# A change to a kernel

A Trainium2 kernel in raw Bass. Each change is traced through the code before it is run; then its result is given, and at the end why.

## The inputs

From the reference program:

~~~python
D_MODEL = 1024
BATCH = 1
SEQ = 512
DEPTH = 2
HEAD_DIM = 64
N_Q_HEADS = 8
N_KV_HEADS = 2
GQA_GROUP = N_Q_HEADS // N_KV_HEADS
ATTN_WIDTH = N_Q_HEADS * HEAD_DIM
KV_WIDTH = N_KV_HEADS * HEAD_DIM
N_CONV_GROUPS = 8
CONV_WIDTH = N_CONV_GROUPS * HEAD_DIM
MIX_WIDTH = ATTN_WIDTH + CONV_WIDTH
CONV_K = 3
WINDOW = 128
BLOCK = 128
D_FF = 2816
NORM_EPS = 1e-6
Q_END = ATTN_WIDTH
K_END = Q_END + KV_WIDTH
V_END = K_END + KV_WIDTH
CB_END = V_END + CONV_WIDTH
CC_END = CB_END + CONV_WIDTH
CH_END = CC_END + CONV_WIDTH
IN_WIDTH = CH_END
DEPTH_2 = 1
CONV_CH = D_MODEL // 2
CONV_WIDTH_2 = 31
MLA_HEADS = 8
QK_NOPE = D_MODEL // 16
QK_ROPE = D_MODEL // 32
V_DIM = D_MODEL // 16
Q_LORA = 3 * D_MODEL // 8
KV_LORA = D_MODEL // 4
N_BRANCH = 2
IN_COLS = 2 * CONV_CH + Q_LORA + KV_LORA + QK_ROPE + N_BRANCH * D_MODEL
MEM_LEN = 256
X_HEADS = 4
X_HEAD_DIM = D_MODEL // 8
D_FF_2 = 4 * D_MODEL
Q_BLOCK = 128
ROPE_THETA = 10000.0
EPS = 1e-6
_drawn_inputs = setup_inputs
def setup_inputs(seed=0):
    out = dict(first_inputs(seed))
    for name, value in second_inputs(seed + 1).items():
        if name != "x":
            out[name + "_2"] = value
    return out
def setup_inputs(seed=0):
    import zlib
    import numpy as np
    out = dict(_drawn_inputs(seed))
    spreads = {}
    factors = {'attn_sink': 4.452,
     'norm_mix_g_2': 6.8,
     'conv_b_2': 4.358,
     'conv_ln_g_2': 7.323,
     'conv_ln_b_2': 8.0,
     'q_norm_g_2': 8.0,
     'kv_norm_g_2': 8.0,
     'norm_xattn_g_2': 8.0,
     'norm_mem_g_2': 8.0,
     'norm_mlp_g_2': 10.12,
     'final_norm_g_2': 8.003}
    for name, (base, spread) in spreads.items():
        noise = np.random.default_rng([zlib.crc32(name.encode()), seed]).standard_normal(out[name].shape)
        drawn = base * np.exp(spread * noise) if base else spread * noise
        out[name] = __import__('jax').numpy.asarray(drawn.astype(out[name].dtype))
    for name, factor in factors.items():
        out[name] = (out[name] * factor).astype(out[name].dtype)
    return out
~~~

## The kernel

This version passes the check below. Parts that the changes do not touch are left out, as marked.

~~~python
from collections import namedtuple
from contextlib import ExitStack
import concourse.bass as bass
from concourse import mybir
P = 128
ALU = mybir.AluOpType
ACT = mybir.ActivationFunctionType
AX = mybir.AxisListType
F32 = mybir.dt.float32
F32R = mybir.dt.float32r
ds = bass.ds
RING = 4
AHEAD = 3
UNIT = 8 * P
LANDED = 64
MASKED = 1e30
def build(nc, t, out):
    S, D = t["x"].shape[1:]
    L, _, FF = t["ffn1_wg"].shape
    KC = D // P
# ... lines 21 to 27 left out
    CC = CW // P
# ... lines 29 to 37 left out
    QC, KVC = QL // P, KVL // P
# ... lines 39 to 45 left out
    FP = FF2 // P // 2
# ... lines 47 to 54 left out
    QT = S // 2
# ... lines 56 to 77 left out
    NETS = [net_of(nf) for nf in range(2 * L)]
    MPLAIN, MHT = 8, HT + 2
    MGROUPS = [(0, 6), (6, 12), (12, 18), (18, 24), (24, 2 * FP)]
    MFAST = (2 * FP - MPLAIN) // 2
# ... lines 82 to 84 left out
    MSIDES = {(w, i): MUNITS[2 * w + 1 + i] for w in range(-1, MFAST) for i in range(2) if w >= 0 or i}
    ctx = ExitStack()
    with ctx:
        def sem(name):
            return ctx.enter_context(nc.semaphore(name))
        LINE, ROW = 64, 512
# ... lines 91 to 94 left out
        def sb(name, cols, dt=F32, off=None, rows=P):
            if off is None:
                off = -(-at[0] // LINE) * LINE
                at[0] = off + cols * 4
            return nc.alloc_sbuf_tensor_at(name, [rows, cols], dt, offset=off)
        ident = sb("ident", P)
        ones = sb("ones", P)
        mask = sb("mask", P)
        st = sb("st", 4 * 8)
        st2 = sb("st2", 32)
        fin = sb("fin", 2 * TB)
        aligned(4 * S)
        x = sb("x", KC * S)
        X_AT = at[0]
        xhi = sb("xhi", KC * S, F32R)
        xlo = sb("xlo", KC * S, F32R)
        raw = sb("raw", RING * UNIT)
        whi = sb("whi", RING * UNIT, F32R)
        wlo = sb("wlo", RING * UNIT, F32R)
        P2_AT = at[0]
        inv = sb("inv", S)
        acc = sb("acc", S)
        sqt = sb("sqt", S)
        var = sb("var", S)
        inv6 = sb("inv6", S)
        tw = sb("tw", 4 * S, off=acc.manual_sbuf_range[0])
        acch = sb("acch", S, F32R, off=inv6.manual_sbuf_range[0])
# ... lines 122 to 124 left out
        identr = sb("identr", P, F32R)
# ... lines 126 to 128 left out
        cvec = sb("cvec", 3 * CC)
# ... lines 130 to 133 left out
        first_inv = sb("first_inv", S)
# ... lines 135 to 140 left out
        hid12l = sb("hid12l", S, F32R, off=first_inv.manual_sbuf_range[0])
        rows2 = dist[:, 0:P]
        rows3 = dist[:, P:2 * P]
        tmp = [sb(f"tmp{i}", S) for i in range(4)]
        hid13h = sb("hid13h", S, F32R, off=tmp[0].manual_sbuf_range[0])
        hid13l = sb("hid13l", S, F32R, off=tmp[2].manual_sbuf_range[0])
        aligned(ROW)
        region = at[0]
        hhi = sb("hhi", HT * S, F32R)
        at[0] += ROW // 2
        hlo = sb("hlo", HT * S, F32R)
        xsh = sb("xsh", 4 * 4 * QT, F32R)
        xsl = sb("xsl", 4 * 4 * QT, F32R)
        xg2 = sb("xg2", 2 * S, off=hhi.manual_sbuf_range[0] + (HT - 2) * S * 4)
        cwh = sb("cwh", 2 * S, F32R)
        xsum = sb("xsum", 4 * QT, off=hlo.manual_sbuf_range[0] + (HT - 2) * S * 4)
# ... lines 157 to 165 stand in the diff
        sq0 = sb("sq0", KC * S, off=top - KC * S * 4)
        at[0] = region
        yhi = sb("yhi", KC * S, F32R)
        ylo = sb("ylo", KC * S, F32R)
# ... lines 170 to 237 left out
        bank = [ctx.enter_context(nc.psum_tensor(f"bank{i}", [P, 512], F32)) for i in range(3)]
        psS = ctx.enter_context(nc.psum_tensor("psS", [P, 1024], F32))
        psT = ctx.enter_context(nc.psum_tensor("psT", [P, 1024], F32))
# ... lines 241 to 261 left out
        s_used = sem("weights_used")
# ... lines 263 to 281 left out
        s_gs = sem("gate_scaled")
# ... lines 283 to 386 left out
        m_r = sem("mlp_relu_done")
# ... lines 388 to 404 left out
        k_pe = sem("fast_product_done")
        k_sn = sem("fast_partial_copied")
        k_ev = sem("fast_quarter_evicted")
        s_out = [sem(f"out_written{i}") for i in range(2)]
        FFN_UNITS = [net.last_at + KC for net in NETS]
        ADDS = (len(NETS[0].groups) - 1) * KC
# ... lines 411 to 426 left out
        C_XO = C_X3 + len(ORDER3)
        C_MLP = C_XO + KC // 2
        WINDOWS_AT = MPLAIN + 1
        MLAST_AT = WINDOWS_AT + 4 * MFAST
        assert (C_MLP + WINDOWS_AT) % RING == 0
        SIDE_SLOTS = (2, 3)
        FIRST_G, FIRST_ADD = sum(net.fast for net in NETS), 2 * L * ADDS
# ... lines 434 to 467 left out
        def chunk(buf, c, lo=0, n=S):
            return buf[:, c * S + lo:c * S + lo + n]
# ... lines 470 to 491 left out
        def _(sp):
# ... lines 493 to 503 left out
            def ffn(c0, q0, l, nf, wg, wu, wd):
                net = NETS[nf]
                PLAIN, FAST, GROUPS, SIDES, LAST_AT = net.plain, net.fast, net.groups, net.sides, net.last_at
                def down_rows(u, grp, m):
                    load(c0 + u, q0, cols(wd, l, GROUPS[grp][0], GROUPS[grp][1], m * P))
                def side_rows(w, i):
# ... lines 510 to 516 left out
                    for grp, m in chunks:
                        ks = [k for g_, m_, k in unit if m_ == m]
                        k0 = GROUPS[grp][0] + ks[0]
# ... lines 520 to 641 left out
            def mlp_side_rows(w, i):
# ... lines 643 to 648 left out
                for j, (grp, m) in enumerate(chunks):
                    ks = [k for g_, m_, k in MSIDES[w, i] if (g_, m_) == (grp, m)]
                    k0 = MGROUPS[grp][0] + ks[0]
# ... lines 652 to 678 left out
        def _(pe):
            def unit(c, q, dest, tiles, rhs_hi, rhs_lo, start=True, stop=True, ready=None):
                pe.wait_ge(s_split, q + (c + 1 + RING))
                for k in range(tiles):
                    if ready is not None:
                        ready(k)
                    a, b_ = wcols(whi, c, k), wcols(wlo, c, k)
# ... lines 686 to 754 left out
            def ffn(c0, q0, N, nf, sum_at):
                fb = nf * FC
                net = NETS[nf]
                PLAIN, FAST, GROUPS, SIDES, LAST_AT, G0 = net.plain, net.fast, net.groups, net.sides, net.last_at, net.first_g
                tiles_in = net.tiles_in
                def pair(q, f, first):
                    for p in range(2):
# ... lines 762 to 766 left out
                        else:
                            if not first and p == 0:
                                pe.wait_ge(s_gs, f - 1)
# ... lines 770 to 775 left out
                            unit_by_terms(c + 1, q, b(up_b[p][:, :]), N, False)
                        else:
                            unit(c + 1, q, b(up_b[p][:, :]), KC, *xk())
                        if first and p == 0 and sum_at == 1:
# ... lines 780 to 797 stand in the diff
                            if grp or m >= 2:
                                pe.wait_ge(k_xa, nf * ADDS + grp * KC + m - 1)
                            elif m == 0:
                                pe.wait_ge(s_gs, fb + 2 * PLAIN)
# ... lines 802 to 804 left out
                        at_h, last = (GROUPS[grp][0] + k) % HT, k == tiles_in(grp) - 1
                        pe.matmul(dest, whi[:, a:a + P], chunk(hhi, at_h), start=k == 0, stop=False)
                        pe.matmul(dest, whi[:, a:a + P], chunk(hlo, at_h), start=False, stop=False)
                        mm = pe.matmul(dest, wlo[:, a:a + P], chunk(hhi, at_h), start=False, stop=last)
# ... lines 809 to 844 stand in the diff
                    n, f0 = tiles_in(-1), GROUPS[-1][0]
                    for k in range(k0, k1):
                        pe.matmul(down_b[m % 2], wcols(whi, c0 + LAST_AT + m, k), chunk(hhi, (f0 + k) % HT), start=k == 0, stop=False)
                        pe.matmul(down_b[m % 2], wcols(whi, c0 + LAST_AT + m, k), chunk(hlo, (f0 + k) % HT), start=False, stop=False)
                        mm = pe.matmul(down_b[m % 2], wcols(wlo, c0 + LAST_AT + m, k), chunk(hhi, (f0 + k) % HT), start=False, stop=k == n - 1)
                    if k1 == n:
                        mm.then_inc(s_used, 1)
                for w in range(PLAIN):
                    pair(q0 + 4 * w, fb + 2 * w, w == 0)
# ... lines 854 to 860 stand in the diff
                        pe.wait_ge(s_split, q0 + (c0 + LAST_AT + m + 1 + RING))
                        last_down(m, k0, k1)
                for m in range(2, KC):
                    pe.wait_ge(s_x, (N + 1) * KC + m - 1)
                    pe.wait_ge(s_split, q0 + (c0 + LAST_AT + m + 1 + RING))
                    last_down(m, 0, n)
            def scores(l, s):
                blk, g = s // 2, s % 2
                n = P if blk == 0 else 2 * P
                k0 = max(blk - 1, 0) * P
# ... lines 871 to 904 left out
            def mix(l, q, N):
                c = FFN_UNITS[2 * l]
                ev = l * (6 + 3 * CC)
                for i, dest in ((0, bank[0]), (1, bank[1])):
                    for k0 in (0, 4):
                        ready = None
                        if i == 0:
                            ready = lambda k, k0=k0: pe.wait_ge(s_xl, N * KC + (k0 + k + 1))
# ... lines 913 to 944 left out
                for k0, k1 in ((0, KC - 1), (KC - 1, KC)):
                    for m in range(2):
                        pe.wait_ge(s_split, q + (c + m + 1 + RING))
                        for k in range(k0, k1):
                            if m == 0 and k >= 4:
                                pe.wait_ge(c_yl, l * CC + k - 3)
                            wh, wl = wcols(whi, c + m, k), wcols(wlo, c + m, k)
# ... lines 952 to 997 left out
            def project(h, part):
                c = unit_of("head", h)
                dest, k0, n, l0 = (bank_of[("hq", h)], 0, QC, 0) if part == "q" else (bank_of[("hk", h)], QC, KVC, QC)
                for k in range(n):
                    wh, wl = wcols(whi, c, k0 + k), wcols(wlo, c, k0 + k)
# ... lines 1003 to 1089 left out
            for i in range(TB):
                if i == TB - 1:
                    pe.wait_ge(s_i2, evicted("g", 0))
                for k in range(KVC):
                    lh, ll = chunk(lath, QC + k, i * P, P), chunk(latl, QC + k, i * P, P)
                    wh, wl = whi[:, a + k * S:a + (k + 1) * S], wlo[:, a + k * S:a + (k + 1) * S]
# ... lines 1096 to 1147 left out
            for m in range(KC):
# ... lines 1149 to 1156 left out
                for j, dest, rh, rl in ((0, mc_b[m % 2], chi, clo), (1, mg_b[m % 2], a2h, a2l)):
                    if m == 0 and j == 1:
                        pe.wait_ge(a_ol, ATT1 + MLA_STEPS)
                    for k in range(4):
                        wh, wl = wcols(whi, c, 4 * j + k), wcols(wlo, c, 4 * j + k)
# ... lines 1162 to 1235 left out
            def cross_out(m, heads):
                c, i = C_XO + m // 2, m % 2
                pe.wait_ge(s_split, c + 1 + RING)
                for k in heads:
                    pe.wait_ge(d_ol, k + 1)
                    wh, wl = wcols(whi, c, 4 * i + k), wcols(wlo, c, 4 * i + k)
# ... lines 1242 to 1291 left out
            for m in range(5, KC):
                cross_out(m, range(H3))
            mlp_b = [bank[0][:, :], bank[1][:, :], bank[2][:, :], down_b[1]]
# ... lines 1295 to 1312 stand in the diff
                    if k == 0 and r >= 3:
                        pe.wait_ge(k_xa, FIRST_ADD + r - 2)
                    elif k == 0 and r == 2:
                        pe.wait_ge(m_r, MPLAIN)
# ... lines 1317 to 1319 left out
                    hh, hl = hidden(MGROUPS[grp][0] + k)
                    pe.matmul(dest, whi[:, a:a + P], hh, start=k == 0, stop=False)
                    pe.matmul(dest, whi[:, a:a + P], hl, start=False, stop=False)
                    mm = pe.matmul(dest, wlo[:, a:a + P], hh, start=False, stop=k == mlp_tiles(grp) - 1)
# ... lines 1324 to 1359 stand in the diff
                c, (f0, f1) = C_MLP + MLAST_AT + m, MGROUPS[-1]
                for k in range(k0, k1):
                    hh, hl = hidden(f0 + k)
                    pe.matmul(down_b[m % 2], wcols(whi, c, k), hh, start=k == 0, stop=False)
                    pe.matmul(down_b[m % 2], wcols(whi, c, k), hl, start=False, stop=False)
                    mm = pe.matmul(down_b[m % 2], wcols(wlo, c, k), hh, start=False, stop=k == f1 - f0 - 1)
                if k1 == f1 - f0:
                    mm.then_inc(s_used, 1)
            for f in range(MPLAIN):
                if f == 0:
                    two_units_by_terms(C_MLP, mlp_b, FINAL1 + 2, mlp_sum)
                elif f >= 2:
                    if f >= 4:
                        pe.wait_ge(m_r, f - 3)
                    unit(C_MLP + f, 0, mlp_b[f % 4], KC, *xk())
            pe.wait_ge(s_split, C_MLP + MPLAIN + 1 + RING)
            mlp_side(-1, 1).then_inc(s_used, 1)
# ... lines 1377 to 1383 stand in the diff
                for m in range(2):
                    pe.wait_ge(s_split, C_MLP + MLAST_AT + m + 1 + RING)
                    mlp_last(m, k0, k1)
            for m in range(2, KC):
                pe.wait_ge(s_x, (FINAL1 + 3) * KC + m - 1)
                pe.wait_ge(s_split, C_MLP + MLAST_AT + m + 1 + RING)
# ... lines 1390 to 1412 left out
        def _(act):
            def split(c, q, tiles=8):
# ... lines 1415 to 1418 left out
                act.activation(whi[:, a:a + n], raw[:, a:a + n], ACT.Copy).then_inc(s_hi, 1)
# ... lines 1420 to 1429 left out
            def ffn(c0, q0, N, nf):
                fb = nf * FC
                net = NETS[nf]
                PLAIN, FAST, LAST_AT, G0 = net.plain, net.fast, net.last_at, net.first_g
                side_cols, side_ends, UNIT_TILES = net.side_cols, net.side_ends, net.unit_tiles
                QUARTERS_AT, EARLY = net.quarters_at, net.early
                def landing(c):
                    act.wait_ge(landed[slot(c)], q0 * (LANDED // RING) + LANDED * (c // RING + 1))
                def corner_hi(j):
                    c, g = c0 + 4 * (PLAIN + j), G0 + j
                    landing(c)
                    if g:
                        act.wait_ge(k_pe, 5 * g - 3)
                    act.activation(cwh[:, :], raw[:, 0:UNIT], ACT.Copy).then_inc(k_h, 1)
                def sums_hi(j, i):
                    c, g = c0 + 4 * (PLAIN + j), G0 + j
                    if i:
                        act.wait_ge(s_split, q0 + c + 1 + RING)
                    else:
                        act.wait_ge(k_t, 2 * g + 2)
                    act.wait_ge(s_used, q0 + c - RING + 1 + 2 * i)
                    act.activation(whi[:, 2 * i * UNIT:(2 * i + 1) * UNIT], tw[:, i * UNIT:(i + 1) * UNIT], ACT.Copy).then_inc(s_hi, 1)
                def whole_hi(j, i):
                    c = c0 + 4 * (PLAIN + j)
                    landing(c + 2 + i)
                    act.wait_ge(s_used, q0 + c - RING + 2 + 2 * i)
                    a, b_, n = (2 * i + 1) * UNIT, (2 + i) * UNIT, side_cols(j, i)
                    act.activation(whi[:, a:a + n], raw[:, b_:b_ + n], ACT.Copy).then_inc(s_hi, 1)
                    act.activation(wlo[:, a:a + n], raw[:, b_:b_ + n], ACT.Copy, scale=-1.0).then_inc(k_nh, 1)
                def last_hi(j):
                    c, g = c0 + 4 * (PLAIN + j), G0 + j
                    landing(c + 1)
                    if g:
                        act.wait_ge(k_pe, 5 * g)
                    act.activation(dwh[:, :], raw[:, UNIT + S:2 * UNIT], ACT.Copy).then_inc(k_h, 1)
# ... lines 1465 to 1480 left out
                def quarters_hi(i):
                    act.wait_ge(k_xs, 16 * nf + 4 * i + 4)
                    act.activation(xsh[:, i * 4 * QT:(i + 1) * 4 * QT], xsum[:, :], ACT.Copy).then_inc(k_xh, 1)
                def pair(j):
                    u, f, fi = 4 * j, fb + 2 * j, 2 * j
                    for p in range(2):
# ... lines 1487 to 1496 left out
                        act.wait_ge(s_gs, f + p + 1)
# ... lines 1498 to 1509 left out
                def fast_window(w):
                    u, g, f = 4 * (PLAIN + w), G0 + w, fb + 2 * PLAIN + w
                    on = w + 1 < FAST
                    if w:
# ... lines 1514 to 1521 stand in the diff
                    if on:
# ... lines 1523 to 1540 stand in the diff
                        ahead(u + 6)
                    act.wait_ge(s_gs, f + 1)
                    act.activation(tmp[1][:, :], tmp[1][:, :], ACT.Silu).then_inc(s_si, 1)
                    if on:
# ... lines 1545 to 1559 left out
            def mix(l, q, N):
# ... lines 1561 to 1570 left out
                for i in range(5):
# ... lines 1572 to 1574 left out
                    if i == 2:
                        act.wait_ge(s_vt, l + 1)
                        act.activation(vhi[:, :], psT[:, 0:S], ACT.Copy).then_inc(s_vh, 1)
# ... lines 1578 to 1590 left out
                for u in range(3 * CC + 1):
# ... lines 1592 to 1598 left out
                    if 0 <= u - 2 < STEPS1:
# ... lines 1600 to 1602 left out
                        act.activation(pthi[:, 0:n], psT[:, 0:n], ACT.Copy).then_inc(a_th, 1)
# ... lines 1604 to 1928 left out
            def mlp_corner_hi(j):
                c, g = C_MLP + WINDOWS_AT + 4 * j, FIRST_G + j
                mlp_landing(c)
                act.wait_ge(k_pe, 5 * g - 3)
                act.activation(cwh[:, :], raw[:, 0:UNIT], ACT.Copy).then_inc(k_h, 1)
            def mlp_sums_hi(j, i):
# ... lines 1935 to 1940 left out
                act.activation(whi[:, 2 * i * UNIT:(2 * i + 1) * UNIT], tw[:, i * UNIT:(i + 1) * UNIT], ACT.Copy).then_inc(s_hi, 1)
            def mlp_whole_hi(j, i):
# ... lines 1943 to 1945 left out
                a, b_, n = (2 * i + 1) * UNIT, (2 + i) * UNIT, len(MSIDES[j, i]) * P
                act.activation(whi[:, a:a + n], raw[:, b_:b_ + n], ACT.Copy).then_inc(s_hi, 1)
                act.activation(wlo[:, a:a + n], raw[:, b_:b_ + n], ACT.Copy, scale=-1.0).then_inc(k_nh, 1)
            def mlp_last_hi(j):
                c, g = C_MLP + WINDOWS_AT + 4 * j, FIRST_G + j
                mlp_landing(c + 1)
                act.wait_ge(k_pe, 5 * g)
                act.activation(dwh[:, :], raw[:, UNIT + S:2 * UNIT], ACT.Copy).then_inc(k_h, 1)
            def mlp_ahead(u):
                if u == MPLAIN:
                    split(C_MLP + u, 0, len(MSIDES[-1, 1]))
                elif u < MLAST_AT + KC:
                    split(C_MLP + u, 0)
# ... lines 1959 to 1965 left out
            def mlp_quarters_hi(i):
                act.wait_ge(k_xs, 16 * (2 * L) + 4 * i + 4)
                act.activation(xsh[:, i * 4 * QT:(i + 1) * 4 * QT], xsum[:, :], ACT.Copy).then_inc(k_xh, 1)
            def mlp_square(f, src, dest):
                act.wait_ge(m_r, f + 1)
# ... lines 1971 to 1973 left out
            def mlp_window(w):
                g, f = FIRST_G + w, MPLAIN + 2 * w
                on = w + 1 < MFAST
# ... lines 1977 to 2001 stand in the diff
                mlp_square(f + 1, tmp[3], tmp[3])
            for f in range(MPLAIN - 2):
                mlp_ahead(f + AHEAD)
# ... lines 2005 to 2033 left out
        def _(dve):
# ... lines 2035 to 2060 left out
            def ffn(c0, q0, N, nf):
                fb = nf * FC
                net = NETS[nf]
                PLAIN, FAST, LAST_AT, G0 = net.plain, net.fast, net.last_at, net.first_g
# ... lines 2065 to 2067 left out
                def landing(c):
                    dve.wait_ge(landed[slot(c)], q0 * (LANDED // RING) + LANDED * (c // RING + 1))
# ... lines 2070 to 2115 left out
                def quarters_lo(i):
                    dve.wait_ge(k_xh, 4 * nf + i + 1)
                    rows = slice(i * 4 * QT, (i + 1) * 4 * QT)
                    dve.tensor_tensor(xsl[:, rows], xsum[:, :], xsh[:, rows].bitcast(F32), ALU.subtract).then_inc(k_xl, 1)
                def pair(j):
                    u, f, fi = 4 * j, fb + 2 * j, 2 * j
                    c = q0 + c0 + u
                    for p in range(2):
# ... lines 2124 to 2131 left out
                        dve.tensor_tensor(tmp[p][:, :], b(gate_b[p][:, :]), inv[:, :], ALU.mult).then_inc(s_gs, 1)
# ... lines 2133 to 2142 left out
                        dve.tensor_tensor(tmp[2 + p][:, :], b(up_b[p][:, :]), inv[:, :], ALU.mult).then_inc(s_us, 1)
# ... lines 2144 to 2149 left out
                def side_adds(w, i):
                    ends = side_ends(w, i)
                    if ends:
                        dve.wait_ge(s_used, q0 + c0 + 4 * (PLAIN + w) + 2 + 2 * i)
# ... lines 2154 to 2161 left out
                def fast_window(w):
                    u, g, f = 4 * (PLAIN + w), G0 + w, fb + 2 * PLAIN + w
                    c = q0 + c0 + u
                    on = w + 1 < FAST
                    t1, t2 = quarter
# ... lines 2167 to 2174 stand in the diff
                        sums_lo(w + 1, 0)
# ... lines 2176 to 2198 stand in the diff
                    dve.tensor_tensor(tmp[3][:, :], tmp[3][:, :], tmp[1][:, :], ALU.mult).then_inc(s_h, 1)
                    if on:
                        last_lo(w + 1)
                    hidden_lo(w)
                for w in range(PLAIN):
                    pair(w)
                for w in range(FAST):
                    fast_window(w)
                side_adds(FAST - 1, 1)
                for m in range(KC):
                    ahead(LAST_AT + m + AHEAD)
                    dve.wait_ge(s_used, q0 + c0 + LAST_AT + m + 1)
# ... lines 2211 to 2227 left out
            def mix(l, q, N):
# ... lines 2229 to 2240 left out
                dve.tensor_tensor(tmp[0][:, :], bank[0][:, :], inv[:, :], ALU.mult).then_inc(s_vs, 1)
                c += 2
                for i in range(5):
# ... lines 2244 to 2249 left out
                    dve.scalar_tensor_tensor(tmp[1 + i % 2][:, :], bank[(1 + i) % 3][:, :], HD ** -0.5 if i else 1.0,
                                             inv[:, :], ALU.mult, ALU.mult).then_inc(s_qs, 1)
                    if i == 2:
                        dve.wait_ge(s_vh, l + 1)
                        dve.tensor_tensor(vlo[:, :], psT[:, 0:S], vhi[:, :].bitcast(F32), ALU.subtract).then_inc(s_vl, 1)
# ... lines 2255 to 2260 left out
                def conv_part(u, c):
# ... lines 2262 to 2267 left out
                    dve.tensor_tensor(dest[:, :], bank[u % 3][:, :], inv[:, :], ALU.mult).then_inc(c_ev, 1)
# ... lines 2269 to 2616 left out
            for m in range(KC):
                split(C_MRG + m + AHEAD, 0)
                dve.wait_ge(s_used, C_MRG + m + 1)
                t1, t2 = tmp[m % 2][:, :], tmp[2 + m % 2][:, :]
# ... lines 2621 to 2764 left out
            def mlp_corner_lo(j):
                dve.wait_ge(k_h, 2 * (FIRST_G + j) + 1)
# ... lines 2767 to 2778 left out
            def mlp_sums_lo(j, i):
                dve.wait_ge(s_hi, C_MLP + WINDOWS_AT + 4 * j + 1 + 2 * i)
# ... lines 2781 to 2783 left out
            def mlp_last_lo(j):
                dve.wait_ge(k_h, 2 * (FIRST_G + j) + 2)
                dve.tensor_tensor(dwl[:, :], raw[:, UNIT + S:2 * UNIT], dwh[:, :].bitcast(F32), ALU.subtract).then_inc(s_split, 2)
            def mlp_ahead(u):
                if u == MPLAIN:
                    split(C_MLP + u, 0, len(MSIDES[-1, 1]))
                elif u < MLAST_AT + KC:
                    split(C_MLP + u, 0, 8, 2 if u == MLAST_AT else 1)
# ... lines 2792 to 2803 left out
            def mlp_quarters_lo(i):
                dve.wait_ge(k_xh, 4 * (2 * L) + i + 1)
                rows = slice(i * 4 * QT, (i + 1) * 4 * QT)
                dve.tensor_tensor(xsl[:, rows], xsum[:, :], xsh[:, rows].bitcast(F32), ALU.subtract).then_inc(k_xl, 1)
            def mlp_side_adds(w, i):
                ends = mlp_side_ends(w, i)
                if ends:
                    dve.wait_ge(s_used, C_MLP + WINDOWS_AT + 4 * w + 2 + 2 * i)
# ... lines 2812 to 2816 left out
                dve.tensor_tensor(hl, full[:, :], hh.bitcast(F32), ALU.subtract).then_inc(m_lo, 1)
            def mlp_window(w):
                c, g, f = C_MLP + WINDOWS_AT + 4 * w, FIRST_G + w, MPLAIN + 2 * w
                on = w + 1 < MFAST
# ... lines 2821 to 2829 stand in the diff
                    mlp_sums_lo(w + 1, 0)
# ... lines 2831 to 2852 stand in the diff
                mlp_hidden_lo(f, tmp[1])
                mlp_hidden_lo(f + 1, tmp[3])
            def mlp_relu(f):
                dve.wait_ge(s_used, C_MLP + f + 1)
                dve.scalar_tensor_tensor(tmp[f % 2][:, :], mlp_b[f % 4], 0.0, inv[:, :], ALU.max, ALU.mult).then_inc(m_r, 1)
# ... lines 2858 to 2879 left out
            for m in range(KC):
                mlp_ahead(MLAST_AT + m + AHEAD)
                dve.wait_ge(s_used, C_MLP + MLAST_AT + m + 1)
# ... lines 2883 to 2905 left out
        def _(pool):
# ... lines 2907 to 2997 left out
            def sides_lo(first, cols):
                for w in range(len(cols)):
                    for i in range(2):
                        a, b_, n = (2 * i + 1) * UNIT, (2 + i) * UNIT, cols[w][i]
# ... lines 3002 to 3087 left out
~~~

## The check

Each version is built for the chip and then run in the instruction-level simulator with its race detector on. The run must end, and the outputs must be finite and agree with the reference within bounds. A version can fail by a data race, a semaphore race, a deadlock, NaN or inf, wrong values, a read of memory that it has not written, or a refusal by the build. The simulator fills memory that was never written with NaN and refuses most reads of bytes that still belong to an earlier tile.

## Change 1, to the kernel above

~~~diff
--- before.py
+++ after.py
@@ -157,9 +157,18 @@
         cwl = sb("cwl", 2 * S, F32R)
         dwh = sb("dwh", S, F32R)
         dwl = sb("dwl", S, F32R)
-        part = [sb(f"part{i}", QT) for i in range(3)]
+        part = [sb(f"part{i}", S) for i in range(2)]
         assert at[0] <= nc.sbuf_usable_end, (at[0], nc.sbuf_usable_end)
         top = at[0]
+        assert xlo.manual_sbuf_range[0] == xhi.manual_sbuf_range[0] + 4 * KC * S
+        assert xsl.manual_sbuf_range[0] == xsh.manual_sbuf_range[0] + 16 * KC * QT // 2
+        xhl = sb("xhl", 2 * KC * S, F32R, off=xhi.manual_sbuf_range[0])
+        xshl = sb("xshl", 2 * 16 * QT, F32R, off=xsh.manual_sbuf_range[0])
+        paired = lambda a, lo: a[:, :].rearrange("p (h n) -> p h n", h=2)[:, :, lo:lo + QT]
+        folds = lambda a: a.rearrange("p (h n) -> p h n", h=2)
+        part.append(sb("part2", S, off=first_inv.manual_sbuf_range[0]))
+        assert cvec.manual_sbuf_range[0] >= identr.manual_sbuf_range[0] + 4 * S
+        mlp_part = part[:2] + [sb("mlp_part2", S, off=identr.manual_sbuf_range[0])]
         at[0] = region
         xin = sb("xin", TB * D)
         rows1 = sb("rows1", P)
@@ -780,18 +789,17 @@
                             if nf:
                                 norm_sum(N)
                             pe.wait_ge(s_x, N * KC + 3)
-                def terms(dest, wh, wl, at_w, moving, start, stop, resumed=False):
+                def terms(dest, wh, wl, at_w, moving, start, stop):
                     for k in range(4):
                         a, b_ = wh[:, at_w + k * P:at_w + (k + 1) * P], wl[:, at_w + k * P:at_w + (k + 1) * P]
-                        mh, ml = moving(k)
-                        pe.matmul(dest, a, mh, start=start and k == 0, stop=False, skip_group_check=resumed)
-                        pe.matmul(dest, a, ml, start=False, stop=False, skip_group_check=resumed)
-                        mm = pe.matmul(dest, b_, mh, start=False, stop=stop and k == 3, skip_group_check=resumed)
+                        mhl, mh = moving(k)
+                        pe.matmul(folds(dest), a, mhl, start=start and k == 0, stop=False, skip_group_check=True)
+                        mm = pe.matmul(dest[:, 0:QT], b_, mh, start=False, stop=stop and k == 3, skip_group_check=True)
                     return mm
                 def corner(k0, t0):
-                    return lambda k: (chunk(xhi, k0 + k, t0, QT), chunk(xlo, k0 + k, t0, QT))
+                    return lambda k: (paired(xhl, (k0 + k) * S + t0), chunk(xhi, k0 + k, t0, QT))
                 def summed(j):
-                    return lambda k: (xsh[:, (4 * k + j) * QT:(4 * k + j + 1) * QT], xsl[:, (4 * k + j) * QT:(4 * k + j + 1) * QT])
+                    return lambda k: (paired(xshl, (4 * k + j) * QT), xsh[:, (4 * k + j) * QT:(4 * k + j + 1) * QT])
                 def side(w, i):
                     for j, (grp, m, k) in enumerate(SIDES[w][i]):
                         if k == 0:
@@ -809,36 +817,36 @@
                     return mm
                 def fast_window(w):
                     c, q, g = c0 + 4 * (PLAIN + w), q0, G0 + w
-                    bank_a, bank_c, bank_d = bank[0][:, 0:QT], bank[1][:, 0:QT], psT[:, 0:QT]
+                    bank_a, bank_c, bank_d = bank[0][:, :], bank[1][:, :], psT[:, 0:S]
                     pe.wait_ge(k_lo, 3 * g + 1)
                     if w:
-                        pe.wait_ge(k_ev, 4 * g - 1)
+                        pe.wait_ge(k_ev, 7 * g - 2)
                     else:
                         pe.wait_ge(s_gs, fb + 2 * PLAIN - 1)
                     terms(bank_a, cwh, cwl, 0, corner(0, 0), True, True).then_inc(k_pe, 1)
                     if w:
-                        pe.wait_ge(k_ev, 4 * g - 3)
+                        pe.wait_ge(k_ev, 7 * g - 6)
                     terms(bank_d, cwh, cwl, S, corner(4, 0), True, True).then_inc(k_pe, 1)
                     pe.wait_ge(k_lo, 3 * g + 2)
-                    pe.wait_ge(k_sn, 3 * g + 1)
+                    pe.wait_ge(k_sn, 4 * g + 1)
                     if w == 0:
                         pe.wait_ge(k_xl, 4 * nf + 4)
-                    terms(bank_a, whi, wlo, 0, summed(1), False, True, True).then_inc(k_pe, 1)
+                    terms(bank_a, whi, wlo, 0, summed(1), False, True).then_inc(k_pe, 1)
                     if w:
-                        pe.wait_ge(k_ev, 4 * g)
+                        pe.wait_ge(k_ev, 7 * g - 1)
                     else:
                         pe.wait_ge(s_us, fb + 2 * PLAIN - 1)
                     terms(bank_c, whi, wlo, S, summed(0), True, True).then_inc(s_used, 1)
                     pe.wait_ge(k_lo, 3 * g + 3)
-                    pe.wait_ge(k_sn, 3 * g + 2)
-                    terms(bank_a, whi, wlo, 2 * UNIT, summed(2), False, True, True).then_inc(k_pe, 1)
+                    pe.wait_ge(k_sn, 4 * g + 2)
+                    terms(bank_a, whi, wlo, 2 * UNIT, summed(2), False, True).then_inc(k_pe, 1)
                     pe.wait_ge(k_sl[0], 16 * (g + 1))
                     side(w, 0).then_inc(s_used, 1)
-                    pe.wait_ge(k_sn, 3 * g + 3)
-                    terms(bank_a, whi, wlo, 2 * UNIT + S, corner(4, QT), False, True, True).then_inc(s_used, 1)
+                    pe.wait_ge(k_sn, 4 * g + 3)
+                    terms(bank_a, whi, wlo, 2 * UNIT + S, corner(4, QT), False, True).then_inc(s_used, 1)
                     pe.wait_ge(s_split, q + c + 3 + RING)
-                    pe.wait_ge(k_ev, 4 * g + 2)
-                    terms(bank_c, dwh, dwl, 0, summed(3), False, True, True).then_inc(k_pe, 1)
+                    pe.wait_ge(k_ev, 7 * g + 3)
+                    terms(bank_c, dwh, dwl, 0, summed(3), False, True).then_inc(k_pe, 1)
                     pe.wait_ge(k_sl[1], 16 * (g + 1))
                     side(w, 1).then_inc(s_used, 1)
                 def last_down(m, k0, k1):
@@ -854,7 +862,7 @@
                 for w in range(FAST):
                     fast_window(w)
                 n = tiles_in(-1)
-                pe.wait_ge(k_ev, 4 * (G0 + FAST) - 3)
+                pe.wait_ge(k_ev, 7 * (G0 + FAST) - 6)
                 for k0, k1 in ((0, n - 1), (n - 1, n)):
                     pe.wait_ge(s_hl, fb + FC - n + k1)
                     for m in range(2):
@@ -1295,18 +1303,17 @@
             def mlp_sum():
                 pe.wait_ge(s_sq, (FINAL1 + 3) * KC)
                 pe.matmul(psO[:, :], ones[:, :], acc[:, :], start=True, stop=True).then_inc(s_ss, 1)
-            def mlp_terms(dest, wh, wl, at_w, moving, start, stop, resumed=False):
+            def mlp_terms(dest, wh, wl, at_w, moving, start, stop):
                 for k in range(4):
                     a, b_ = wh[:, at_w + k * P:at_w + (k + 1) * P], wl[:, at_w + k * P:at_w + (k + 1) * P]
-                    mh, ml = moving(k)
-                    pe.matmul(dest, a, mh, start=start and k == 0, stop=False, skip_group_check=resumed)
-                    pe.matmul(dest, a, ml, start=False, stop=False, skip_group_check=resumed)
-                    mm = pe.matmul(dest, b_, mh, start=False, stop=stop and k == 3, skip_group_check=resumed)
+                    mhl, mh = moving(k)
+                    pe.matmul(folds(dest), a, mhl, start=start and k == 0, stop=False, skip_group_check=True)
+                    mm = pe.matmul(dest[:, 0:QT], b_, mh, start=False, stop=stop and k == 3, skip_group_check=True)
                 return mm
             def mlp_corner(k0, t0):
-                return lambda k: (chunk(xhi, k0 + k, t0, QT), chunk(xlo, k0 + k, t0, QT))
+                return lambda k: (paired(xhl, (k0 + k) * S + t0), chunk(xhi, k0 + k, t0, QT))
             def mlp_summed(j):
-                return lambda k: (xsh[:, (4 * k + j) * QT:(4 * k + j + 1) * QT], xsl[:, (4 * k + j) * QT:(4 * k + j + 1) * QT])
+                return lambda k: (paired(xshl, (4 * k + j) * QT), xsh[:, (4 * k + j) * QT:(4 * k + j + 1) * QT])
             def mlp_side(w, i):
                 for j, (grp, m, k) in enumerate(MSIDES[w, i]):
                     r = grp * KC + m
@@ -1324,36 +1331,36 @@
                 return mm
             def mlp_window(w):
                 c, g = C_MLP + WINDOWS_AT + 4 * w, FIRST_G + w
-                bank_a, bank_c, bank_d = bank[0][:, 0:QT], bank[1][:, 0:QT], psT[:, 0:QT]
+                bank_a, bank_c, bank_d = bank[0][:, :], bank[1][:, :], psT[:, 0:S]
                 pe.wait_ge(k_lo, 3 * g + 1)
                 if w:
-                    pe.wait_ge(k_ev, 4 * g - 1)
+                    pe.wait_ge(k_ev, 7 * g - 2)
                 else:
                     pe.wait_ge(m_r, 5)
                 mlp_terms(bank_a, cwh, cwl, 0, mlp_corner(0, 0), True, True).then_inc(k_pe, 1)
                 if w:
-                    pe.wait_ge(k_ev, 4 * g - 3)
+                    pe.wait_ge(k_ev, 7 * g - 6)
                 mlp_terms(bank_d, cwh, cwl, S, mlp_corner(4, 0), True, True).then_inc(k_pe, 1)
                 pe.wait_ge(k_lo, 3 * g + 2)
-                pe.wait_ge(k_sn, 3 * g + 1)
+                pe.wait_ge(k_sn, 4 * g + 1)
                 if w == 0:
                     pe.wait_ge(k_xl, 8 * L + 4)
-                mlp_terms(bank_a, whi, wlo, 0, mlp_summed(1), False, True, True).then_inc(k_pe, 1)
+                mlp_terms(bank_a, whi, wlo, 0, mlp_summed(1), False, True).then_inc(k_pe, 1)
                 if w:
-                    pe.wait_ge(k_ev, 4 * g)
+                    pe.wait_ge(k_ev, 7 * g - 1)
                 else:
                     pe.wait_ge(m_r, 6)
                 mlp_terms(bank_c, whi, wlo, S, mlp_summed(0), True, True).then_inc(s_used, 1)
                 pe.wait_ge(k_lo, 3 * g + 3)
-                pe.wait_ge(k_sn, 3 * g + 2)
-                mlp_terms(bank_a, whi, wlo, 2 * UNIT, mlp_summed(2), False, True, True).then_inc(k_pe, 1)
+                pe.wait_ge(k_sn, 4 * g + 2)
+                mlp_terms(bank_a, whi, wlo, 2 * UNIT, mlp_summed(2), False, True).then_inc(k_pe, 1)
                 pe.wait_ge(k_sl[0], 16 * (g + 1))
                 mlp_side(w, 0).then_inc(s_used, 1)
-                pe.wait_ge(k_sn, 3 * g + 3)
-                mlp_terms(bank_a, whi, wlo, 2 * UNIT + S, mlp_corner(4, QT), False, True, True).then_inc(s_used, 1)
+                pe.wait_ge(k_sn, 4 * g + 3)
+                mlp_terms(bank_a, whi, wlo, 2 * UNIT + S, mlp_corner(4, QT), False, True).then_inc(s_used, 1)
                 pe.wait_ge(s_split, c + 3 + RING)
-                pe.wait_ge(k_ev, 4 * g + 2)
-                mlp_terms(bank_c, dwh, dwl, 0, mlp_summed(3), False, True, True).then_inc(k_pe, 1)
+                pe.wait_ge(k_ev, 7 * g + 3)
+                mlp_terms(bank_c, dwh, dwl, 0, mlp_summed(3), False, True).then_inc(k_pe, 1)
                 pe.wait_ge(k_sl[1], 16 * (g + 1))
                 mlp_side(w, 1).then_inc(s_used, 1)
             def mlp_last(m, k0, k1):
@@ -1377,7 +1384,7 @@
             for w in range(MFAST):
                 mlp_window(w)
             n = mlp_tiles(-1)
-            pe.wait_ge(k_ev, 4 * (FIRST_G + MFAST) - 3)
+            pe.wait_ge(k_ev, 7 * (FIRST_G + MFAST) - 6)
             pe.wait_ge(k_xa, FIRST_ADD + (len(MGROUPS) - 1) * KC - 2)
             for k0, k1 in ((0, n - 1), (n - 1, n)):
                 pe.wait_ge(m_lo, MGROUPS[-1][0] + k1)
@@ -1514,8 +1521,8 @@
                         whole_hi(w, 1)
                     act.wait_ge(k_pe, 5 * g + 1)
                     if g:
-                        act.wait_ge(k_ev, 4 * g - 3)
-                    act.activation(part[0][:, :], bank[0][:, 0:QT], ACT.Copy).then_inc(k_sn, 1)
+                        act.wait_ge(k_ev, 7 * g - 5)
+                    act.activation(part[0][:, :], bank[0][:, :], ACT.Copy).then_inc(k_sn, 1)
                     if w == 0:
                         hidden_hi(-1)
                         whole_hi(0, 1)
@@ -1523,18 +1530,21 @@
                         corner_hi(w + 1)
                     act.wait_ge(k_pe, 5 * g + 3)
                     if g:
-                        act.wait_ge(k_ev, 4 * g)
-                    act.activation(part[2][:, :], bank[0][:, 0:QT], ACT.Copy).then_inc(k_sn, 1)
+                        act.wait_ge(k_ev, 7 * g)
+                    act.activation(part[2][:, :], bank[0][:, :], ACT.Copy).then_inc(k_sn, 1)
                     act.wait_ge(k_pe, 5 * g + 4)
                     if g:
-                        act.wait_ge(k_ev, 4 * g - 2)
-                    act.activation(part[1][:, :], bank[0][:, 0:QT], ACT.Copy).then_inc(k_sn, 1)
+                        act.wait_ge(k_ev, 7 * g - 2)
+                    act.activation(part[1][:, :], bank[0][:, :], ACT.Copy).then_inc(k_sn, 1)
                     if on:
                         sums_hi(w + 1, 0)
                         whole_hi(w + 1, 0)
                     else:
                         ahead(u + 4)
                         ahead(u + 5)
+                    act.wait_ge(s_used, q0 + c0 + u + 3)
+                    act.wait_ge(k_ev, 7 * g + 4)
+                    act.activation(part[1][:, 0:QT], bank[0][:, QT:S], ACT.Copy).then_inc(k_sn, 1)
                     if on:
                         sums_hi(w + 1, 1)
                     else:
@@ -1977,25 +1987,31 @@
                 if w:
                     mlp_whole_hi(w, 1)
                 act.wait_ge(k_pe, 5 * g + 1)
-                act.wait_ge(k_ev, 4 * g - 3)
-                act.activation(part[0][:, :], bank[0][:, 0:QT], ACT.Copy).then_inc(k_sn, 1)
+                act.wait_ge(k_ev, 7 * g - 5)
+                act.activation(part[0][:, :], bank[0][:, :], ACT.Copy).then_inc(k_sn, 1)
                 if w == 0:
                     mlp_whole_hi(0, 1)
                 if on:
                     mlp_corner_hi(w + 1)
                 act.wait_ge(k_pe, 5 * g + 3)
-                act.wait_ge(k_ev, 4 * g)
-                act.activation(part[2][:, :], bank[0][:, 0:QT], ACT.Copy).then_inc(k_sn, 1)
+                act.wait_ge(k_ev, 7 * g + 0)
+                act.activation(mlp_part[2][:, :], bank[0][:, :], ACT.Copy).then_inc(k_sn, 1)
                 act.wait_ge(k_pe, 5 * g + 4)
-                act.wait_ge(k_ev, 4 * g - 2)
-                act.activation(part[1][:, :], bank[0][:, 0:QT], ACT.Copy).then_inc(k_sn, 1)
+                act.wait_ge(k_ev, 7 * g - 2)
+                act.activation(part[1][:, :], bank[0][:, :], ACT.Copy).then_inc(k_sn, 1)
                 if on:
                     mlp_sums_hi(w + 1, 0)
                     mlp_whole_hi(w + 1, 0)
+                else:
+                    for j in range(AHEAD - 1):
+                        mlp_ahead(MLAST_AT + j)
+                act.wait_ge(s_used, C_MLP + WINDOWS_AT + 4 * w + 3)
+                act.wait_ge(k_ev, 7 * g + 4)
+                act.activation(part[1][:, 0:QT], bank[0][:, QT:S], ACT.Copy).then_inc(k_sn, 1)
+                if on:
                     mlp_sums_hi(w + 1, 1)
                 else:
-                    for j in range(AHEAD):
-                        mlp_ahead(MLAST_AT + j)
+                    mlp_ahead(MLAST_AT + AHEAD - 1)
                 mlp_square(f, tmp[1], tmp[1])
                 if on:
                     mlp_last_hi(w + 1)
@@ -2167,8 +2183,10 @@
                     if w:
                         side_adds(w - 1, 1)
                     dve.wait_ge(k_pe, 5 * g + 2)
-                    dve.wait_ge(k_sn, 3 * g + 1)
-                    dve.tensor_tensor(tmp[1][:, t1], psT[:, 0:QT], part[0][:, :], ALU.add).then_inc(k_ev, 1)
+                    dve.wait_ge(k_sn, 4 * g + 1)
+                    dve.tensor_tensor(part[0][:, :], psT[:, 0:S], part[0][:, :], ALU.add).then_inc(k_ev, 1)
+                    dve.wait_ge(k_ev, 7 * g + 1)
+                    dve.tensor_tensor(tmp[1][:, t1], part[0][:, t1], part[0][:, t2], ALU.add).then_inc(k_ev, 1)
                     if on:
                         corner_lo(w + 1)
                         weight_sums(w + 1)
@@ -2176,23 +2194,28 @@
                     else:
                         ahead(u + 4)
                     dve.wait_ge(k_pe, 5 * g + 4)
-                    dve.wait_ge(k_sn, 3 * g + 3)
+                    dve.wait_ge(k_sn, 4 * g + 3)
+                    dve.tensor_tensor(part[1][:, :], bank[1][:, :], part[1][:, :], ALU.add).then_inc(k_ev, 1)
                     dve.wait_ge(s_hl, f)
-                    dve.tensor_tensor(tmp[3][:, t2], bank[1][:, 0:QT], part[1][:, :], ALU.add).then_inc(k_ev, 1)
+                    dve.wait_ge(k_ev, 7 * g + 3)
+                    dve.tensor_tensor(tmp[3][:, t2], part[1][:, t1], part[1][:, t2], ALU.add).then_inc(k_ev, 1)
                     side_adds(w, 0)
                     if not on:
                         ahead(u + 5)
                     dve.wait_ge(s_used, c + 3)
-                    dve.tensor_tensor(tmp[1][:, t2], bank[0][:, 0:QT], inv[:, t2], ALU.mult).then_inc(k_ev, 1)
-                    dve.wait_ge(k_ev, 4 * g + 1)
-                    dve.tensor_tensor(tmp[1][:, t1], tmp[1][:, t1], inv[:, t1], ALU.mult).then_inc(s_gs, 1)
+                    dve.wait_ge(k_sn, 4 * g + 4)
+                    dve.tensor_tensor(tmp[1][:, t2], bank[0][:, 0:QT], part[1][:, t1], ALU.add).then_inc(k_ev, 1)
+                    dve.wait_ge(k_ev, 7 * g + 5)
+                    dve.tensor_tensor(tmp[1][:, :], tmp[1][:, :], inv[:, :], ALU.mult).then_inc(s_gs, 1)
                     if on:
                         sums_lo(w + 1, 1)
                     else:
                         ahead(u + 6)
                     dve.wait_ge(k_pe, 5 * g + 5)
-                    dve.tensor_tensor(tmp[3][:, t1], bank[1][:, 0:QT], part[2][:, :], ALU.add).then_inc(k_ev, 1)
-                    dve.wait_ge(k_ev, 4 * g + 4)
+                    dve.tensor_tensor(part[2][:, :], bank[1][:, :], part[2][:, :], ALU.add).then_inc(k_ev, 1)
+                    dve.wait_ge(k_ev, 7 * g + 6)
+                    dve.tensor_tensor(tmp[3][:, t1], part[2][:, t1], part[2][:, t2], ALU.add).then_inc(k_ev, 1)
+                    dve.wait_ge(k_ev, 7 * g + 7)
                     dve.tensor_tensor(tmp[3][:, :], tmp[3][:, :], inv[:, :], ALU.mult).then_inc(s_us, 1)
                     dve.wait_ge(s_us, f + 1)
                     dve.wait_ge(s_si, f + 1)
@@ -2821,9 +2844,11 @@
                 t1, t2 = halves
                 mlp_side_adds(w - 1, 1)
                 dve.wait_ge(k_pe, 5 * g + 2)
-                dve.wait_ge(k_sn, 3 * g + 1)
+                dve.wait_ge(k_sn, 4 * g + 1)
+                dve.tensor_tensor(part[0][:, :], psT[:, 0:S], part[0][:, :], ALU.add).then_inc(k_ev, 1)
                 dve.wait_ge(m_lo, f)
-                dve.tensor_tensor(tmp[1][:, t1], psT[:, 0:QT], part[0][:, :], ALU.add).then_inc(k_ev, 1)
+                dve.wait_ge(k_ev, 7 * g + 1)
+                dve.tensor_tensor(tmp[1][:, t1], part[0][:, t1], part[0][:, t2], ALU.add).then_inc(k_ev, 1)
                 if on:
                     mlp_corner_lo(w + 1)
                     mlp_weight_sums(w + 1)
@@ -2831,22 +2856,27 @@
                 else:
                     mlp_ahead(MLAST_AT)
                 dve.wait_ge(k_pe, 5 * g + 4)
-                dve.wait_ge(k_sn, 3 * g + 3)
-                dve.tensor_tensor(tmp[3][:, t2], bank[1][:, 0:QT], part[1][:, :], ALU.add).then_inc(k_ev, 1)
+                dve.wait_ge(k_sn, 4 * g + 3)
+                dve.tensor_tensor(part[1][:, :], bank[1][:, :], part[1][:, :], ALU.add).then_inc(k_ev, 1)
+                dve.wait_ge(k_ev, 7 * g + 3)
+                dve.tensor_tensor(tmp[3][:, t2], part[1][:, t1], part[1][:, t2], ALU.add).then_inc(k_ev, 1)
                 mlp_side_adds(w, 0)
                 if not on:
                     mlp_ahead(MLAST_AT + 1)
                 dve.wait_ge(s_used, c + 3)
-                dve.scalar_tensor_tensor(tmp[1][:, t2], bank[0][:, 0:QT], 0.0, inv[:, t2], ALU.max, ALU.mult).then_inc(k_ev, 1)
-                dve.wait_ge(k_ev, 4 * g + 1)
-                dve.scalar_tensor_tensor(tmp[1][:, t1], tmp[1][:, t1], 0.0, inv[:, t1], ALU.max, ALU.mult).then_inc(m_r, 1)
+                dve.wait_ge(k_sn, 4 * g + 4)
+                dve.tensor_tensor(tmp[1][:, t2], bank[0][:, 0:QT], part[1][:, t1], ALU.add).then_inc(k_ev, 1)
+                dve.wait_ge(k_ev, 7 * g + 5)
+                dve.scalar_tensor_tensor(tmp[1][:, :], tmp[1][:, :], 0.0, inv[:, :], ALU.max, ALU.mult).then_inc(m_r, 1)
                 if on:
                     mlp_sums_lo(w + 1, 1)
                 else:
                     mlp_ahead(MLAST_AT + 2)
                 dve.wait_ge(k_pe, 5 * g + 5)
-                dve.tensor_tensor(tmp[3][:, t1], bank[1][:, 0:QT], part[2][:, :], ALU.add).then_inc(k_ev, 1)
-                dve.wait_ge(k_ev, 4 * g + 4)
+                dve.tensor_tensor(mlp_part[2][:, :], bank[1][:, :], mlp_part[2][:, :], ALU.add).then_inc(k_ev, 1)
+                dve.wait_ge(k_ev, 7 * g + 6)
+                dve.tensor_tensor(tmp[3][:, t1], mlp_part[2][:, t1], mlp_part[2][:, t2], ALU.add).then_inc(k_ev, 1)
+                dve.wait_ge(k_ev, 7 * g + 7)
                 dve.scalar_tensor_tensor(tmp[3][:, :], tmp[3][:, :], 0.0, inv[:, :], ALU.max, ALU.mult).then_inc(m_r, 1)
                 if on:
                     mlp_last_lo(w + 1)
~~~

### Trace

1. Hunks in order.
- Allocation: `part` goes from 3×QT to 2×S columns. `xhl` and `xshl` alias xhi+xlo and xsh+xsl. `part2` lies on `first_inv`, `mlp_part2` on `identr`. Three asserts are added.
- PE `terms`: the hi and lo moving operands merge into one [P,2,QT] matmul into `folds(dest)`; the wl term goes to `dest[:, 0:QT]`.
- PE `fast_window`: bank[0], bank[1] and psT are used 512 wide; k_ev is 7 per window, k_sn 4.
- PE tail wait on k_ev; the same three hunks follow for the MLP.
- ACT (ffn, mlp): full-bank copies, and a fourth copy `part[1][:, 0:QT] <- bank[0][:, QT:S]`.
- DVE (ffn, mlp): each eviction from psT and bank[1] becomes an add and a fold.

2. Shapes and space. S=512, QT=256, KC=8. `part` grows from 3072 to 4096 bytes; the total cannot be formed from the printed lines. xhi is 16384 bytes, a multiple of 64, so xlo follows it directly. xsh is 4096×4 = 16384 bytes and 16·8·256//2 = 16384, so both asserts hold. `paired(xhl, lo)` has highest lo 7·512+256, ending at 4096, with a second-half step of 4096 elements, which fits 16 bits. The matmul output is 512 fp32, one bank. Each DVE add has one PSUM input. The third assert depends on lines 126 to 128, which are left out.

3. PSUM flags. The start matmul covers all 512 columns of the bank, so all bits are set, and later matmuls without start accumulate. Columns 0:QT hold wh·xh + wl·xh and columns QT:S hold wh·xl; folding the halves restores the old sum.

4. DVE k_ev increments in window g:
- 7g+1: part0 += psT
- 7g+2: fold part0 into tmp1[t1]
- 7g+3: part1 += bank1
- 7g+4: fold part1 into tmp3[t2]
- 7g+5: tmp1[t2] = bank0[0:QT] + part1[t1]
- 7g+6: part2 += bank1
- 7g+7: fold part2 into tmp3[t1]

ACT k_sn increments: 4g+1 part0, 4g+2 part2, 4g+3 part1, 4g+4 part1 half.

5. PE waits, with g=1 as example. The bank_a restart waits `7 * g - 2` = 5, the last DVE read of bank0 in window 0; that read waited k_sn 4, so ACT's fourth read is covered too. bank_d waits 7−6 = 1, the psT read. bank_c waits 7−1 = 6, the last bank1 read. The bank_c resume waits 7g+3, the first bank1 read of its own window. The bank_a resumes wait k_sn 4g+1, 4g+2, 4g+3, each the copy before. For the last window g=G0+FAST−1 the tail wait is 7(g+1)−6 = 7g+1, the psT read. All map onto the old meaning.

6. ACT writes against earlier DVE reads. part0 waits 7g−5 = 7(g−1)+2, the fold of part0. part2 waits 7g = 7(g−1)+7, the fold of part2. part1 waits 7g−2 = 7(g−1)+5, its last reader. The fourth copy waits `k_ev, 7 * g + 4` (fold of part1 done) and s_used c+3 (last bank_a matmul done). DVE's bank0 read waits `k_sn, 4 * g + 4`, so ACT and DVE do not touch bank0 together. The read of part2 at 7g+6 follows the wait for k_sn 4g+3, which includes 4g+2.

7. DVE same-engine order. Each fold waits for the increment of its add (7g+1, 7g+3, 7g+6). The full tmp1 multiply waits 7g+5, and the tmp3 multiply waits 7g+7. `s_hl, f` and `m_lo, f` still precede the writes they guarded.

8. Can the new ACT wait close a cycle? k_ev 7g+4 needs k_sn 4g+3 (issued earlier on ACT), k_pe 5g+4, `sums_lo(w+1,0)` and s_hl f. `sums_lo(w+1,0)` needs ACT's `sums_hi(w+1,0)`, which comes after the part1 copy on ACT and needs s_used c+1 and k_t from DVE's `weight_sums`; DVE issues that before `sums_lo`. It precedes the fourth copy. s_used c+3 needs side(w,0), whose k_xa waits are met by `side_adds(w-1, ·)`, and k_sn 4g+3. DVE reaches `k_sn, 4 * g + 4` after `side_adds(w, 0)` (s_used c+2) and, in the last window, `ahead(u + 5)`, whose ACT counterpart precedes the fourth copy. In the MLP's last window ACT issues mlp_ahead for j=0,1 before the copy and j=2 after; DVE needs j=2 only after k_ev 7g+5. `sums_hi(w+1,1)` already waited s_used c+3. No cycle appears in these lines.

9. Does `part2` collide with another name? The printed allocation has `hid12l = sb("hid12l", S, F32R, off=first_inv.manual_sbuf_range[0])`, the same bytes. The MLP sets `MHT = HT + 2`, and hid12 and hid13 are the two extra hidden tiles, which gives HT=12. The MLP window uses `mlp_part[2]` on `identr` instead, avoiding hid12l. For the FFN, the printed PE reads use `% HT` with `chunk(hhi, at_h)` and `chunk(hlo, at_h)`, so indices stay in 0..11 and hid12l is not read there.

10. Is `first_inv` itself live when ACT writes part2? At g=0 the write waits only `k_pe, 3`. That matmul group follows PE's wait `s_gs, fb + 2 * PLAIN - 1`. The printed FFN scalings all read `inv`, not `first_inv`. Readers of `first_inv` are in lines left out. For g=0, PE's wait for s_us of the last plain pair comes after k_pe 3; no reader of `first_inv` is printed there.

11. `mlp_part2` covers 2048 bytes from `identr` (512 bytes) through the unprinted buffers of lines 126 to 128, bounded by the assert before `cvec`. It is written only in the final MLP windows, after a chain through k_pe 5g+3, which depends on the cross-attention output. Later users of those buffers are left out. The first access under each new name, `part2` and `mlp_part2`, is the ACT copy of all 512 columns, so no unwritten read arises. `xhl` and `xshl` are read-only aliases of bytes written as xhi, xlo, xsh, xsl. The passing kernel places `acch` on `inv6` with another dtype, which shows aliases build. Their ordering is the same as before: `k_xl, 4 * nf + 4` for the sums, and earlier PE waits for x.

12. First windows. At w=0 PE writes the full banks after s_gs and s_us, which release full gate and up banks. psT[:, 0:S] widens from QT inside the same bank, with no wait at w=0 before or after the change. Its earlier users are outside the plain pairs. part0 and part1 at g=0 have no earlier user in the windows.

13. Weighing. All counts, bank releases and folds agree, and no printed line leads to a cycle or an unordered access. What remains rests on unprinted lines: the 1 KiB of growth, the liveness of `first_inv` and of the buffers after `identr`, and the 3-D float32r matmul with a folded output. The riskiest new access is ACT's fourth copy into `part[1][:, 0:QT]` from bank0, closed by `act.wait_ge(k_ev, 7 * g + 4)` and `dve.wait_ge(k_sn, 4 * g + 4)`. The forecast is a pass, with a race on an aliased buffer or a build refusal as the next most likely outcomes.

Verdict before the run: it passes the check (chance of passing: 70 in 100).

### Result

The version read memory that it had not written, or went out of bounds.

~~~text
RuntimeError: Attempt to read data for sbuf tensor xhl_106 (id: 63) accessed memory that's potentially conflicting with
  - xhi_56 (line 99, 
~~~

## Trying a fix

The message, cut after `xhi_56 (line 99, `, refuses a read through `xhl_106` because its bytes conflict with `xhi_56`. The change allocates `xhl` as another tensor at xhi's offset, but no printed line writes under that name: the writers use `xhi` and `xlo`. `corner(0, 0)` then reads `paired(xhl, (k0 + k) * S + t0)`, columns from 0 and from KC*S = 4096. Step 11 took the aliases as harmless because `acch` shares bytes with `inv6`; that shows only that they build. `xshl` over `xsh` and `xsl` has the same slip, in both networks. A repair must give writer and reader one tensor. Allocating each pair once, with the old names as slices of it, keeps the merged operand and cures every reader at one place; the two layout asserts then hold by construction.

~~~diff
--- before.py
+++ after.py
@@ -107,6 +107,6 @@
         x = sb("x", KC * S)
         X_AT = at[0]
-        xhi = sb("xhi", KC * S, F32R)
-        xlo = sb("xlo", KC * S, F32R)
+        xhl = sb("xhl", 2 * KC * S, F32R)
+        xhi, xlo = xhl[:, 0:KC * S], xhl[:, KC * S:2 * KC * S]
         raw = sb("raw", RING * UNIT)
         whi = sb("whi", RING * UNIT, F32R)
@@ -150,6 +150,6 @@
         at[0] += ROW // 2
         hlo = sb("hlo", HT * S, F32R)
-        xsh = sb("xsh", 4 * 4 * QT, F32R)
-        xsl = sb("xsl", 4 * 4 * QT, F32R)
+        xshl = sb("xshl", 2 * 16 * QT, F32R)
+        xsh, xsl = xshl[:, 0:16 * QT], xshl[:, 16 * QT:2 * 16 * QT]
         xg2 = sb("xg2", 2 * S, off=hhi.manual_sbuf_range[0] + (HT - 2) * S * 4)
         cwh = sb("cwh", 2 * S, F32R)
@@ -161,8 +161,4 @@
         assert at[0] <= nc.sbuf_usable_end, (at[0], nc.sbuf_usable_end)
         top = at[0]
-        assert xlo.manual_sbuf_range[0] == xhi.manual_sbuf_range[0] + 4 * KC * S
-        assert xsl.manual_sbuf_range[0] == xsh.manual_sbuf_range[0] + 16 * KC * QT // 2
-        xhl = sb("xhl", 2 * KC * S, F32R, off=xhi.manual_sbuf_range[0])
-        xshl = sb("xshl", 2 * 16 * QT, F32R, off=xsh.manual_sbuf_range[0])
         paired = lambda a, lo: a[:, :].rearrange("p (h n) -> p h n", h=2)[:, :, lo:lo + QT]
         folds = lambda a: a.rearrange("p (h n) -> p h n", h=2)
~~~

Writes and merged reads now name one tensor at the same offsets, so the refusal should go and the space total stays. `hhi` with `xg2` on its tail suggests that ownership goes by bytes, so an overlay on one half should spare the other. The risks are a left-out line that needs `xhi` or `xsh` to be a tensor, such as one that takes its offset, and a hidden fault at `first_inv` or `identr`. A pass is somewhat more likely than not. Chance of passing: 62 in 100.

The patched version passed the check.

The run confirms that the refusal was over which tensor owned the bytes, and that the left-out lines accept slices. The patch only quiets the check: every matmul reads the same bytes under the same waits. It gives up the separate handles of `xhi`, `xlo`, `xsh` and `xsl` and two asserts now true by construction. The `xshl` hunk was not run alone, and the patched version was not run on a chip.

## Why change 1 failed

The check's stated rule decides the case: the simulator refuses most reads of bytes that still belong to an earlier tile. Before the change each half was read under the name that had written it, by `chunk(xhi, k0 + k, t0, QT)` and `chunk(xlo, k0 + k, t0, QT)`.

Only the checker objects: the Trainium skill, "SBUF — State Buffer", describes an operand as a start address with steps and counts, which both versions share. Neither was run on a chip.

The trace in hindsight. Step 11 went wrong. It asked who writes first under `part2` and `mlp_part2`, then excused the other two names: "`xhl` and `xshl` are read-only aliases of bytes written as xhi, xlo, xsh, xsl." That sentence states the fault. The accesses to `acch` are left out, so it proved nothing about reads through an overlay. The diff holds every use of `xhl` and `xshl`, all reads, and the check's text gives the refusal rule.

Step 12's claim about earlier users of psT rests on unprinted lines. Step 13 named the aliased scratch on `first_inv` and after `identr` among its risks, but left out the reads through `xhl` and `xshl`. The counts of steps 2 and 4 to 7 recount correctly. The patched version keeps `part2` on `first_inv`, where ACT's full copy writes first under the new name.

To carry over. When a change allocates a new tensor at the offset of existing ones to get a wider view, list its accesses and look for a write under that name before the first read. For most reads, an overlay that is only read is refused by the simulator even when addresses and waits are right.
